# A change to a kernel

A Trainium2 kernel in raw Bass. Each change is traced through the code before it is run; then its result is given, and at the end why.

## The inputs

From the reference program:

~~~python
D_MODEL = 1024
BATCH = 1
SEQ = 256
DEPTH = 2
N_HEADS = 8
N_KV_HEADS = 2
HEAD_DIM = 64
GQA_GROUP = N_HEADS // N_KV_HEADS
ATTN_WIDTH = N_HEADS * HEAD_DIM
KV_WIDTH = N_KV_HEADS * HEAD_DIM
WINDOW = 128
BLOCK = 128
ROPE_THETA = 500000.0
ROT_DIM = HEAD_DIM // 4
POOL_SIZES = (2, 4, 8, 16)
POOL_WIDTH = D_MODEL // 2
POOL_GROUP = POOL_WIDTH // len(POOL_SIZES)
N_BRANCHES = 2
IN_WIDTH = ATTN_WIDTH + 2 * KV_WIDTH + POOL_WIDTH + N_BRANCHES * D_MODEL
D_FF = 2816
EPS = 1e-6
SSD_D_INNER = D_MODEL
SSD_HEADDIM = 64
SSD_HEADS = SSD_D_INNER // SSD_HEADDIM
SSD_GROUPS = 2
SSD_HPG = SSD_HEADS // SSD_GROUPS
SSD_STATE = 128
SSD_CONV = 4
SSD_CHUNK = 128
SSD_CONV_DIM = SSD_D_INNER + 2 * SSD_GROUPS * SSD_STATE
RET_HEADS = 4
RET_QK_DIM = 128
RET_HEAD_V = D_MODEL // RET_HEADS
RET_CHUNK = 128
ROPE_BASE = 10000.0
ATT_Q_HEADS = 16
ATT_KV_HEADS = 2
ATT_GROUP = ATT_Q_HEADS // ATT_KV_HEADS
ATT_HEAD_DIM = D_MODEL // ATT_Q_HEADS
ATT_BLOCK = 128
REL_BUCKETS = 32
def setup_inputs(seed=0):
    out = dict(first_inputs(seed))
    for name, value in second_inputs(seed + 1).items():
        if name != "x":
            out[name + "_2"] = value
    return out
def setup_inputs(seed=0):
    import zlib
    import numpy as np
    out = dict(_drawn_inputs(seed))
    spreads = {}
    factors = {'b_gate': 5.766, 'attn_sink': 8.0, 'attn_sinks_2': 6.973}
    for name, (base, spread) in spreads.items():
        noise = np.random.default_rng([zlib.crc32(name.encode()), seed]).standard_normal(out[name].shape)
        drawn = base * np.exp(spread * noise) if base else spread * noise
        out[name] = __import__('jax').numpy.asarray(drawn.astype(out[name].dtype))
    for name, factor in factors.items():
        out[name] = (out[name] * factor).astype(out[name].dtype)
    return out
~~~

## The kernel

This version passes the check below. Parts that the changes do not touch are left out, as marked.

~~~python
from contextlib import ExitStack
import numpy as np
import concourse.bass as bass
from concourse import mybir
ALU = mybir.AluOpType
ACT = mybir.ActivationFunctionType
AX = mybir.AxisListType
F32 = mybir.dt.float32
F32R = mybir.dt.float32r
ds = bass.ds
P = 128
EPS = 1e-6
SLOTS = 4
# ... lines 14 to 29 left out
    def use(self, name, i=0):
        return self.at[name, i]
MIXER_UNITS = (21, 56)
WORK = (
    [("pool", 2), ("mixp", 2), ("qkT", 3), ("scores00", 4), ("scores01", 4), ("probsT00", 4), ("probsT01", 4),
# ... lines 35 to 41 stand in the diff
    [("turn_r", 4), ("turn_s", 4), ("turn_y", 4)],
)
CHUNKS = (
    [("q", (0,)), ("kv", (1,)), ("p", (0,)), ("gate", (1, 0, 1)), ("pv0", (0,)), ("gate_b", (1,)), ("br_p", (1, 1)),
     ("br_a", (0, 1))],
# ... lines 47 to 51 left out
def tables(depth):
    def every(of):
        return [[((b, l, name), n) for name, n in of[b]] for b in range(2) for l in range(depth)]
    norms = []
    for b in range(2):
        for l in range(depth):
# ... lines 58 to 63 left out
        if not b:
            norms.append(((b, depth - 1, "final"), 2))
    chunks = Table(2, every(CHUNKS))
    last = {}
    for b in range(2):
        for l in range(depth):
# ... lines 70 to 72 left out
        last=last,
        work=Table(4, every(WORK)),
# ... lines 75 to 80 left out
def build(nc, a):
    depth, dm, d_ff = a["ffn1_w1"].shape
# ... lines 83 to 89 left out
    first_unit, n = {}, 0
    for b, l, name in stages:
        first_unit[b, l, name] = n
# ... lines 93 to 101 left out
    with ExitStack() as ctx:
        def sb(name, shape, dt=F32):
            return ctx.enter_context(nc.sbuf_tensor(name, shape, dt))
        def sem(name):
            return ctx.enter_context(nc.semaphore(name))
# ... lines 107 to 114 left out
        after = nc.alloc_sbuf_tensor_at("after", [P, 16, 2, P], F32, offset=nc.sbuf_base - 2 * kd * 2 * P * 4)
        ident = sb("ident", [P, P])
        field = sb("field", [P, 14400])
# ... lines 118 to 120 left out
        causal = sb("causal", [P, 3 * P])
# ... lines 122 to 150 left out
        wide_work = ctx.enter_context(nc.psum_tensor("work", [P, 4, 512], F32))
        work = [wide_work[:, i, :] for i in range(4)]
        acc = [ctx.enter_context(nc.psum_tensor(f"acc{i}", [P, 512], F32)) for i in range(4)]
        def view(at, *shape):
# ... lines 155 to 157 left out
            return field[:, at:at + n].rearrange(f"p ({' '.join(names)}) -> p {' '.join(names)}",
                                                 **dict(zip(names, shape)))
        A = dict(
# ... lines 161 to 180 left out
        S = dict(rows=view(2048, 2, 1536), padded=view(5120, 12, 2 * P + 3), z=view(2048, 2, dm), cb=view(4096, 2, 3 * P),
                 conv=lambda t: view(11776 + 256 * t if t < 10 else 9216 + 256 * (t - 10), 2 * P),
                 skip=view(7168, 2, dm), xdt=view(5120, 2, dm), gate=view(9728, 2, dm), seg=view(11776, 6, 2 * P), scaled=view(13312, dm),
                 y=view(7168, 2, dm))
        heads16 = lambda at: sm[:, at:at + 32].rearrange("p (r h) -> p r h", r=2)
# ... lines 186 to 191 stand in the diff
        ret_var, ret_rstd = sm[:, 448:456], sm[:, 456:464]
        top = sm[:, 0:16].rearrange("p (r h) -> p r h", r=2)
        minus_top = sm[:, 16:32].rearrange("p (r h) -> p r h", r=2)
        total = sm[:, 32:48].rearrange("p (r h) -> p r h", r=2)
        sink_e = sm[:, 48:64].rearrange("p (r h) -> p r h", r=2)
# ... lines 197 to 200 left out
        unit_used = [sem(f"unit_used{s}") for s in range(SLOTS)]
        work_filled = [sem(f"work_filled{i}") for i in range(4)]
        work_read = [sem(f"work_read{i}") for i in range(4)]
# ... lines 204 to 214 left out
        blk_loaded = sem("blk_loaded")
# ... lines 216 to 233 left out
        ret_rstd_ready = sem("ret_rstd_ready")
        ret_ready = sem("ret_ready")
        dt_abs_ready = sem("dt_abs_ready")
        dt_exp_ready = sem("dt_exp_ready")
        da_ready = sem("da_ready")
# ... lines 239 to 245 stand in the diff
        y_done = sem("y_done")
        y_ready = sem("y_ready")
        h_ready = sem("h_ready")
        h_added = sem("h_added")
        half_summed = sem("half_summed")
# ... lines 251 to 270 left out
        hidden_turned = sem("hidden_turned")
        hidden_hi = sem("hidden_hi")
        hidden_split = sem("hidden_split")
        post_scaled = sem("post_scaled")
        exponent_set = sem("exponent_set")
# ... lines 276 to 283 stand in the diff
            return short.get(pos, UNIT)
        def raw_count(pos):
            return pos % RAWS, pos // RAWS + 1
        def used_count(pos, r=1):
            slot, n = unit_count(pos)
            return slot, n * 2 + (r + 1)
# ... lines 290 to 297 left out
        def half_count(stage, r):
            block, l, name = stages[stage]
            if name == "m":
                slot, n = used_count(first_unit[stages[stage + 1]] - 2, r)
                return unit_used[slot], n
            return half_summed, 2 * (2 * (depth * block + l) + (name == "f2")) + r + 1
# ... lines 304 to 311 left out
        def ffn_count(block, l, name, per):
            return per * (2 * (depth * block + l) + (name == "f2"))
# ... lines 314 to 316 left out
        def ffn_index(block, l, name):
            return 2 * (depth * block + l) + (name == "f2")
# ... lines 319 to 331 left out
        def _(sp):
            def load(pos, parts):
                at, _ = raw_count(pos)
                if pos >= RAWS:
                    slot, n = used_count(pos - RAWS)
                    sp.wait_ge(unit_used[slot], n)
# ... lines 338 to 355 left out
            def small(block, l, name):
# ... lines 357 to 359 left out
                if name == "f2":
                    sp.dma_start(vec[:, 0:8], a["gain1"][l + (depth * block + 1)]).then_inc(gain1_loaded, 16)
# ... lines 362 to 370 left out
            def mixer_small(block, l):
                if not block:
                    for dst, src in ((band, "band"), (window, "window")):
                        sp.dma_start(dst, a[src]).then_inc(blk_loaded, 16)
                    sp.dma_start(pool_w, a["pool_w"][l].rearrange("g c d -> c g d")) \
                        .then_inc(blk_loaded, 16)
# ... lines 377 to 466 left out
            def constants(j):
                if j:
                    return
                sp.dma_start(field[0:32, 4096:4112], a["rel_bias_2"]).then_inc(consts_loaded, 16)
                sp.dma_start(field[0:32, 4200:4584], a["one_hot"]).then_inc(consts_loaded, 16)
                sp.dma_start(field[0:16, 4600:4984], a["unseen"]).then_inc(consts_loaded, 16)
                sp.dma_start(causal[:, :], a["causal"]).then_inc(consts_loaded, 16)
# ... lines 474 to 476 left out
            def second_block(j):
                if j == 1:
                    for dst, src in ((decay, a["decay"]), (rope2, a["rope2"])):
                        sp.dma_start(dst, src).then_inc(blk_loaded, 16)
                    sp.wait_ge(scratch_stored, 16 * PIECES)
                if 2 <= j < 6:
                    g = j - 2
                    sp.dma_start(rel_bias[:, 4 * g:4 * g + 4, :],
                                 bass.AP(a["scratch"].tensor, P - 1 + 4 * g * 3 * P * P,
                                         [[3 * P - 1, P], [3 * P * P, 4], [1, 2 * P]])) \
                        .then_inc(blk_loaded, 16)
# ... lines 488 to 499 left out
        def _(pool):
# ... lines 501 to 521 left out
            for block in range(2):
                for l in range(depth):
                    for name in ("f1", "m", "f2"):
# ... lines 525 to 528 left out
                                inverse(0, l, 0, r)
                        if block and name == "m":
                            inverse(1, l, 0, 0)
                            pool.wait_ge(ret_var_ready, l + 1)
                            nc.gpsimd.tensor_tensor(ret_rstd, ret_var, minus_half[:, :], ALU.pow) \
# ... lines 534 to 547 stand in the diff
                        if block:
                            for r in range(2):
                                mean_scale(block, l, "post_" + name, r)
                if not block:
                    for r in range(2):
                        mean_scale(0, depth - 1, "final", r)
        @block_.tensor
        def _(pe):
            for s in range(SLOTS):
                pe.sem_inc(unit_used[s], 2)
# ... lines 558 to 569 left out
            def turn(block, l, name, src, pairs, wait):
                for i in pairs:
                    bank, n = count("work", block, l, name, i)
                    wait(i)
                    pe.wait_ge(work_read[bank], n)
                    transposes(bank, src, 2 * i * P).then_inc(work_filled[bank], 1)
            def turned(block, l, name, i):
                bank, n = count("work", block, l, name, i)
                pe.wait_ge(work_read[bank], n + 1)
# ... lines 579 to 591 left out
            def first_chunk(stage, pos, out, early=lambda: None):
                turn_at = 4 if not stage else 7 if stages[stage] == (1, 0, "f1") else 6
                for r in range(2):
                    for q in range(2):
# ... lines 596 to 609 left out
                        last.then_inc(unit_used[slot], 1)
            def ffn(block, name, l):
# ... lines 612 to 615 left out
                def gate_up_turned(pos, step, q):
                    slot, n = unit_count(pos + q)
                    pe.wait_ge(unit_split[slot], n + 1)
                    for s in range(2):
# ... lines 620 to 635 left out
                        last.then_inc(unit_used[slot], 1)
                def gate_up_rows(pos, q, r):
# ... lines 638 to 645 left out
                    last.then_inc(unit_used[slot], 1)
# ... lines 647 to 673 left out
                def down(pos, step, r, k0=0, first=False, end=False):
# ... lines 675 to 680 left out
                    down_part(pos, r, 1, k0, first, end).then_inc(unit_used[slot], 1)
# ... lines 682 to 720 left out
                down_part(u + 3 * steps - 1, 1, 1, 2, end=True).then_inc(unit_used[slot], 1)
                if at == 2:
                    turn_h(stage + 1, 0)
            def part(block, l, name, i, q, pos, r, x, kts=4, cols=512, units=2, turn_name=None):
# ... lines 725 to 735 left out
                last.then_inc(unit_used[slot], 1)
# ... lines 737 to 740 left out
            def project_out(block, l, pos):
                def rows(c, q, r, turn_name=None):
# ... lines 743 to 753 left out
                    last.then_inc(unit_used[slot], 1)
# ... lines 755 to 764 left out
            def fill(block, l, name, i=0):
                bank, n = count("work", block, l, name, i)
                pe.wait_ge(work_read[bank], n)
                return work[bank], work_filled[bank]
# ... lines 769 to 782 left out
            def probs_turned(block, l, g, r, e):
                nk = key_tiles(block, r)
                for hp in range(4):
                    bank, filled = fill(block, l, f"probsT{g}{r}", hp)
# ... lines 787 to 791 left out
                    last.then_inc(filled, 1)
# ... lines 793 to 808 left out
            def turn_mixed(block, l, c):
                turn(block, l, "turn_y", mixed2 if block else A["gate"][0], (2 * c, 2 * c + 1), lambda i: pe.wait_ge(
                    mixed_ready, events(block, l, (4, 4), 2 * c + 2)))
            def mixer1(l):
# ... lines 813 to 826 left out
                pe.wait_ge(blk_loaded, events(0, l, (48, 48), 48))
                pair, n = chunk_count(0, l, "p")
                pe.wait_ge(chunk_read[pair], n)
                for i in range(2):
                    bank, filled = fill(0, l, "pool", i)
# ... lines 832 to 837 left out
                    last.then_inc(filled, 1)
                rows("gate", 0, 1, 0)
                for i in range(2):
                    bank, filled = fill(0, l, "mixp", i)
# ... lines 842 to 845 left out
                    last.then_inc(filled, 1)
                rows("gate", 0, 1, 1)
                pe.wait_ge(rows_ready, events(0, l, ROWS, 1))
                for i in range(3):
                    bank, n = count("work", 0, l, "qkT", i)
                    pe.wait_ge(work_read[bank], n)
                    src, c = (A["qk"], 2 * i * P) if i < 2 else (A["kk"].rearrange("p r g n -> p r (g n)"), 0)
                    transposes(bank, src, c).then_inc(work_filled[bank], 1)
# ... lines 854 to 878 left out
            def mixer2(l):
# ... lines 880 to 883 left out
                def transposed(name, src, tiles, k0=0):
                    for i in range(tiles // 2):
                        bank, n = count("work", 1, l, name, k0 + i)
                        pe.wait_ge(work_read[bank], n)
                        transposes(bank, src, 2 * i * P).then_inc(work_filled[bank], 1)
# ... lines 889 to 903 left out
                for i in range(4):
                    bank, filled = fill(1, l, "decay", i)
# ... lines 906 to 908 left out
                    nc.tensor.matmul(bank[:, 2 * P:3 * P], R["qT"][:, 4 + i, P:2 * P], R["qT"][:, i, P:2 * P],
                                     start=True, stop=True).then_inc(filled, 1)
# ... lines 911 to 932 left out
                for i in range(4):
                    r, hp = divmod(i, 2)
                    bank, filled = fill(1, l, "ret", i)
                    for s in range(2):
                        hd = 2 * hp + s
                        turned(1, l, "decay", hd)
                        v = slice(hd * 256, hd * 256 + 256)
                        last = nc.tensor.matmul(bank[:, s * 256:(s + 1) * 256], R["w"][:, hd, r * P:(r + 1) * P],
                                                R["v"][:, 0, v], start=True, stop=not r)
                        if r:
                            last = nc.tensor.matmul(bank[:, s * 256:(s + 1) * 256], R["w"][:, hd, 2 * P:3 * P],
                                                    R["v"][:, 1, v], start=False, stop=True)
                    last.then_inc(filled, 1)
# ... lines 946 to 969 left out
                both("gate_a1", 0, 1, 28)
                chunk("xbc", 0, 30)
                chunk("xbc", 1, 32)
                chunk("xbc", 2, 34)
# ... lines 974 to 980 stand in the diff
                        bank, n = count("work", 1, l, "xbcT", i)
                        pe.wait_ge(work_read[bank], n)
                        transposes(bank, S["rows"], 2 * i * P).then_inc(work_filled[bank], 1)
                pe.wait_ge(out_split, l + 1)
# ... lines 985 to 994 left out
                def turn_xs(c):
                    pe.wait_ge(xc_ready, 3 * l + c + 1)
                    for r in range(2):
                        bank, filled = fill(1, l, "xsT", 2 * c + r)
                        for t in range(4):
                            last = nc.tensor.transpose(bank[:, t * P:(t + 1) * P],
                                                       S["conv"](4 * c + t)[:, r * P:(r + 1) * P], ident[:, :])
                        last.then_inc(filled, 1)
# ... lines 1003 to 1006 left out
                pe.wait_ge(xc_ready, 3 * l + 3)
                for g in range(2):
                    b, c = S["conv"](8 + g), S["conv"](10 + g)
                    bank, filled = fill(1, l, "cb", g)
# ... lines 1011 to 1023 stand in the diff
                        bank, filled = fill(1, l, "mid", g)
                        nc.tensor.matmul(bank[:, :], S["cb"][:, g, 2 * P:3 * P], S["scaled"][:, g * 512:(g + 1) * 512],
                                         start=True, stop=True).then_inc(filled, 1)
                def weigh(hd):
                    pair, n = count("chunks", 1, l, "ys", hd // 8)
                    if hd % 8 == 0:
                        pe.wait_ge(chunk_read[pair], n * 2)
                    pe.wait_ge(seg_ready, l * 16 + (hd + 1))
                    c, v = (hd % 8) * 64, slice(hd * 64, hd * 64 + 64)
                    w = S["seg"][:, hd % 6, :]
# ... lines 1034 to 1058 stand in the diff
                chunk("br_s", 0, 48, yt, "turn_s")
                both("br_s", 1, 0, 50, yt)
                turn_mixed(1, l, 0)
                both("br_s", 1, 1, 50, yt)
                project_out(1, l, m + 52)
            for block in range(2):
                for l in range(0, depth):
# ... lines 1066 to 1069 left out
        def _(act):
            def split(pos):
# ... lines 1072 to 1076 left out
                act.wait_ge(unit_used[slot], n * 2)
# ... lines 1078 to 1086 left out
            def turn_hi(block, l, name, pairs, dst, k0, scale):
                for i in pairs:
                    bank, n = count("work", block, l, name, i)
                    act.wait_ge(work_filled[bank], n)
# ... lines 1091 to 1103 left out
            def square_out(stage, pos, r):
                slot, n = used_count(pos, r)
                summed, m = half_count(stage, r)
                for c in range(2):
                    if c:
                        act.wait_ge(unit_used[slot], n)
# ... lines 1110 to 1131 left out
            def silu(u, j, r):
                slot, n = used_count(u + 3 * j if j else u + 1, r)
                act.wait_ge(unit_used[slot], n)
                nc.scalar.activation(act_gate[:, r, :], work[2 + r][:, 0:NARROW], ACT.Silu,
                                     scale=rs[:, r:r + 1]).then_inc(silu_ready, 1)
            def enter(stage, end=None):
# ... lines 1138 to 1145 left out
                if name == "f1":
                    act.wait_ge(gain1_loaded, l * 16 + (16 + 16 * depth * block))
                if name == "m":
                    act.wait_ge(vec_loaded, 32 * (depth * block + l) + 32)
# ... lines 1150 to 1183 left out
            def ffn(block, name, l):
# ... lines 1185 to 1199 left out
                def copy_part(dst, step, s, copied):
                    slot, n = used_count(u + 3 * step, s)
                    act.wait_ge(unit_used[slot], n)
# ... lines 1203 to 1248 left out
            def take(block, l, name, i, pos, parts, func=ACT.Copy):
                pair, _ = count("chunks", block, l, name, i)
                for r in range(2):
                    slot, n = used_count(pos, r)
                    act.wait_ge(unit_used[slot], n)
# ... lines 1254 to 1256 left out
            def copy_bank(block, l, name, i, dst):
                bank, n = count("work", block, l, name, i)
                act.wait_ge(work_filled[bank], n)
                nc.scalar.copy(dst, work[bank][:, :].rearrange("p (t n) -> p t n", t=2)).then_inc(work_read[bank], 1)
# ... lines 1261 to 1288 left out
            def copy_probs(block, l, g, r, e):
                n = 2 * P * key_tiles(block, r)
                for hp in range(4):
                    bank, m = count("work", block, l, f"probsT{g}{r}", hp)
                    act.wait_ge(work_filled[bank], m)
                    nc.scalar.copy(e(g, r, hp).rearrange("p s n -> p (s n)"), work[bank][:, 0:n]).then_inc(work_read[bank], 1)
# ... lines 1295 to 1339 left out
            def mixer2(l):
# ... lines 1341 to 1377 left out
                nc.scalar.activation(a_exp, row[:, 16:32], ACT.Exp).then_inc(dt_exp_ready, 1)
# ... lines 1379 to 1408 left out
                slot, n = used_count(m + 25)
                act.wait_ge(unit_used[slot], n)
# ... lines 1411 to 1420 left out
                rows("xbc", 0, 31, S["rows"])
                through(37)
                rows("xbc", 1, 33, S["rows"])
                through(39)
                rows("xbc", 2, 35, S["rows"])
                through(40)
                def take_xbc(i):
                    bank, n = count("work", 1, l, "xbcT", i)
                    act.wait_ge(work_filled[bank], n)
                    for t in range(2):
                        w = vec[:, 88 + 2 * i + t:89 + 2 * i + t]
                        nc.scalar.activation(S["conv"](2 * i + t), work[bank][:, t * 256:(t + 1) * 256], ACT.Copy, scale=w)
                    nc.scalar.copy(S["padded"][:, 2 * i:2 * i + 2, 3:2 * P + 3],
                                   work[bank][:, :].rearrange("p (t n) -> p t n", t=2)).then_inc(work_read[bank], 1)
                act.wait_ge(padded_ready, l + 1)
# ... lines 1436 to 1444 stand in the diff
                        last = nc.scalar.activation(S["conv"](t), S["conv"](t), ACT.Silu, bias=vec[:, 40 + t:41 + t])
                    last.then_inc(xc_ready, 1)
                conv_silu(0)
                through(44)
                rows("z", 0, 41, S["z"], ACT.Silu)
                through(45)
                conv_silu(1)
                through(46)
                conv_silu(2)
# ... lines 1454 to 1465 stand in the diff
                decays(range(0, 3))
                through(47)
                decays(range(3, 6))
                decays(range(6, 9))
# ... lines 1470 to 1473 left out
                gate(1, l, "gate_s", 0, S["gate"][:, :, 0:512], 8)
# ... lines 1475 to 1477 left out
                turn_hi(1, l, "turn_s", range(4), yt_hi, 0, [gain("s") + t for t in range(kd)])
                squares(S["y"], 6, field[:, 2048:3072].bitcast(mybir.dt.bfloat16))
                through(51)
                gate(1, l, "gate_s", 1, S["gate"][:, :, 512:1024], 10)
                through(54)
                turn_hi(1, l, "turn_y", range(2), yt_hi, 0, 0.5)
                through(55)
                turn_hi(1, l, "turn_y", range(2, 4), yt_hi, 0, 0.5)
                through(57)
                enter(number[1, l, "f2"], "post")
            for block in range(2):
                for l in range(0, depth):
# ... lines 1490 to 1493 left out
        def _(dve):
# ... lines 1495 to 1497 left out
            for i in range(4):
                dve.sem_inc(work_read[i], 1)
            for i in range(2):
                dve.sem_inc(chunk_read[i], 2)
            def split(pos):
# ... lines 1503 to 1508 left out
                nc.vector.tensor_tensor(w_lo[:, at, 0:n], raw[:, at, 0:n], w_hi[:, slot, 0:n].bitcast(F32),
                                        ALU.subtract).then_inc(unit_split[slot], 1)
            def split_half(pos, i):
                c = slice(i * UNIT // 2, (i + 1) * UNIT // 2)
                dve.wait_ge(hi_split[pos] if i else first_hi, 1 if i else pos + 1)
                nc.vector.tensor_tensor(w_lo[:, pos, c], raw[:, pos, c], w_hi[:, pos, c].bitcast(F32),
                                        ALU.subtract).then_inc(unit_split[pos] if i else first_split, 1)
            def turn_lo(block, l, name, pairs, hi, lo, k0, scale):
                for i in pairs:
# ... lines 1518 to 1525 left out
                    last.then_inc(work_read[bank], 1)
# ... lines 1527 to 1537 left out
            def summed(stage, pos, r, c):
                slot, n = used_count(pos, r)
                half_sem, m = half_count(stage, r)
                if c:
                    dve.wait_ge(unit_used[slot], n)
# ... lines 1543 to 1570 left out
            def norm_final(r):
                n = norm_count(0, depth - 1, "final", r)
                dve.wait_ge(squared, squared_count(0, depth - 1, "final", r))
# ... lines 1574 to 1584 left out
            def enter(stage, end=None, by=0.5):
                block, l, name = stages[stage]
                u = first_unit[block, l, name]
                if name == "f1":
                    dve.wait_ge(gain1_loaded, l * 16 + (16 + 16 * depth * block))
                if name == "m":
                    dve.wait_ge(vec_loaded, 32 * (depth * block + l) + 32)
# ... lines 1592 to 1625 left out
            def ffn(block, name, l):
# ... lines 1627 to 1630 left out
                def hidden_halves():
                    dve.wait_ge(hidden_hi, steps_before + 1)
                    nc.vector.tensor_tensor(yt_lo[:, 2:4, :], acc[3][:, :].rearrange("p (t n) -> p t n", t=2),
                                            yt_hi[:, 2:4, :].bitcast(F32), ALU.subtract).then_inc(hidden_split, 1)
# ... lines 1635 to 1646 left out
                def hidden_low(step):
                    dve.wait_ge(hidden_hi, steps_before + (step + 1))
                    k = hidden_slot(step)
                    nc.vector.tensor_tensor(yt_lo[:, k:k + 2, :], hid_t, yt_hi[:, k:k + 2, :].bitcast(F32),
                                            ALU.subtract).then_inc(hidden_split, 1)
                def hidden_row(r):
                    dve.wait_ge(hidden_hi, steps_before + (steps + r))
                    k = slice(r * P, (r + 1) * P)
                    nc.vector.tensor_tensor(yt_lo[:, 2:4, k], work[r][:, 0:2 * P].rearrange("p (t n) -> p t n", t=2),
                                            yt_hi[:, 2:4, k].bitcast(F32), ALU.subtract).then_inc(hidden_split, 1)
# ... lines 1657 to 1697 left out
            def add_bias(block, l, name, i, pos, g, slot_, c, rows=range(2)):
                pair, _ = count("chunks", block, l, name, i)
                for r in rows:
                    slot, n = used_count(pos, r)
                    dve.wait_ge(unit_used[slot], n)
# ... lines 1703 to 1710 left out
            def mask_scores(block, l, g, r, e, by_head, sink):
                cols = P * key_tiles(block, r)
                for hp in range(4):
                    bank, n = count("work", block, l, f"scores{g}{r}", hp)
                    dve.wait_ge(work_filled[bank], n)
                    piece = e(g, r, hp)[:, :, 0:cols]
                    nc.vector.scalar_tensor_tensor(
                        piece, work[bank][:, :].rearrange("p (s n) -> p s n", s=2)[:, :, 0:cols], 64 ** -0.5,
                        by_head(r, slice(4 * (hp // 2) + hp % 2, 4 * (hp // 2) + hp % 2 + 3, 2)), ALU.mult, ALU.add).then_inc(work_read[bank], 1)
                    dve.wait_ge(work_read[bank], n + 1)
# ... lines 1721 to 1726 left out
                nc.vector.tensor_tensor(sink_e[:, r, :], sink, top[:, r, :], ALU.subtract).then_inc(tops_ready, 1)
# ... lines 1728 to 1735 left out
            def gated(block, l, name, c, pos, g, k, rows=range(2)):
                pair, _ = count("chunks", block, l, name, c)
                dve.wait_ge(gate_ready, events(block, l, GATES, k))
                for r in rows:
                    slot, n = used_count(pos, r)
                    dve.wait_ge(unit_used[slot], n)
# ... lines 1742 to 1744 left out
            def mixer1(l):
# ... lines 1746 to 1759 left out
                heads = [A["qk"][:, r, :].rearrange("p (h d) -> p h d", d=64) for r in range(2)]
# ... lines 1761 to 1778 left out
                dve.wait_ge(blk_loaded, events(0, l, (48, 48), 48))
# ... lines 1780 to 1806 left out
            def mixer2(l):
# ... lines 1808 to 1817 left out
                tt, stt, ts = nc.vector.tensor_tensor, nc.vector.scalar_tensor_tensor, nc.vector.tensor_scalar
                through(6)
                dve.wait_ge(blk_loaded, 48 * depth + 96)
# ... lines 1821 to 1843 left out
                stt(dt_abs, dt_x, -1.0, dt_x, ALU.mult, ALU.max).then_inc(dt_abs_ready, 1)
                through(11)
                bank, n = count("work", 1, l, "rqkT", 3)
                dve.wait_ge(work_filled[bank], n)
                place_k(B["kk"], lambda r: B["k"][:, r, :]).then_inc(rows_ready, 1)
                through(12)
                for i in range(4):
                    bank, n = count("work", 1, l, "decay", i)
                    dve.wait_ge(work_filled[bank], n)
                    tt(R["w"][:, i, 0:2 * P], work[bank][:, 0:2 * P], decay[:, i, :], ALU.mult)
                    tt(R["w"][:, i, 2 * P:3 * P], work[bank][:, 2 * P:3 * P], decay[:, i, 0:P], ALU.mult) \
                        .then_inc(work_read[bank], 1)
# ... lines 1856 to 1861 left out
                for i in range(4):
                    bank, n = count("work", 1, l, "ret", i)
                    dve.wait_ge(work_filled[bank], n)
# ... lines 1865 to 1870 left out
                ts(ret_var, mv[:, :, 1], EPS, None, ALU.add).then_inc(ret_var_ready, 1)
                for i in range(4):
                    r, hp = divmod(i, 2)
                    bank, n = count("work", 1, l, "ret", i)
                    for s in range(2):
                        hd = 2 * hp + s
                        last = ts(R["v"][:, r, hd * 256:(hd + 1) * 256], work[bank][:, s * 256:(s + 1) * 256],
                                  mv[:, 2 * i + s, 0:1], None, ALU.subtract)
                    last.then_inc(work_read[bank], 1)
# ... lines 1880 to 1884 left out
                for i in range(4):
                    bank, n = count("work", 1, l, "ret", i)
                    dve.wait_ge(work_read[bank], n + 1)
# ... lines 1888 to 1915 left out
                tt(yt_lo[:, 0:4, :], B["oT"], yt_hi[:, 0:4, :].bitcast(F32), ALU.subtract).then_inc(out_split, 1)
# ... lines 1917 to 1920 left out
                nc.vector.memset(S["padded"][:, :, 0:3], 0.0).then_inc(padded_ready, 1)
                through(35)
                dve.wait_ge(dt_exp_ready, l + 1)
                mark(ts(dt_z, dt_e, 2.0, None, ALU.add))
# ... lines 1925 to 1927 left out
                mark(tt(dt_z, dt_z, dt_e, ALU.mult))
                settle()
                mark(tt(dt_z2, dt_z, dt_z, ALU.mult))
                settle()
                mark(ts(dt_q, dt_z2, 1.0 / 17, None, ALU.mult))
                settle()
                for k in range(15, 1, -2):
                    mark(stt(dt_q, dt_q, 1.0 / k, dt_z2, ALU.add, ALU.mult))
                    settle()
                mark(stt(dt_q, dt_q, 1.0, dt_z, ALU.add, ALU.mult))
                settle()
                mark(ts(dt, dt_x, 0.0, None, ALU.max))
                settle()
                mark(stt(dt, dt_q, 2.0, dt, ALU.mult, ALU.add))
                settle()
                stt(da, dt, -1.0, a_exp.unsqueeze(1).broadcast_to([P, 2, 16]), ALU.mult, ALU.mult).then_inc(da_ready, 1)
# ... lines 1944 to 1949 stand in the diff
                x, y = S["padded"], S["conv"]
                def convolve(g):
                    for i in (2 * g, 2 * g + 1):
                        bank, n = count("work", 1, l, "xbcT", i)
                        dve.wait_ge(work_read[bank], n + 1)
                    for tap in range(3):
                        for t in range(4 * g, 4 * g + 4):
                            w = vec[:, 52 + 12 * tap + t:53 + 12 * tap + t]
                            last = stt(y(t), x[:, t, tap:tap + 2 * P], w, y(t), ALU.mult, ALU.add)
# ... lines 1959 to 1963 left out
                def mix_a(c):
# ... lines 1965 to 1968 left out
                    mark(tt(g[0], g[0], g[1], ALU.add))
# ... lines 1970 to 1980 left out
                def rows_xs(c):
                    for r in range(2):
                        bank, n = count("work", 1, l, "xsT", 2 * c + r)
                        dve.wait_ge(work_filled[bank], n)
                        src = work[bank][:, :].rearrange("p (h d) -> p h d", h=8)
                        put = lambda k: S[k][:, r, c * 512:(c + 1) * 512].rearrange("p (h d) -> p h d", h=8)
                        by = lambda v: v.unsqueeze(2).broadcast_to([P, 8, 64])
                        mark(tt(put("xdt"), src, by(dt[:, r, 8 * c:8 * c + 8]), ALU.mult))
# ... lines 1989 to 1994 stand in the diff
                for g in range(2):
                    bank, n = count("work", 1, l, "cb", g)
                    dve.wait_ge(work_filled[bank], n)
                    if not g:
                        dve.wait_ge(work_filled[count("work", 1, l, "cb", 1)[0]], count("work", 1, l, "cb", 1)[1])
                    blocks = work[bank][:, 0:3 * P].rearrange("p (i q) -> p i q", i=3)[:, 0:3:2, :]
                    tt(S["cb"][:, g, 0:2 * P].rearrange("p (i q) -> p i q", i=2), blocks,
                       causal[:, 0:P].unsqueeze(1).broadcast_to([P, 2, P]), ALU.mult)
                    nc.vector.tensor_copy(S["cb"][:, g, 2 * P:3 * P], work[bank][:, P:2 * P]) \
                        .then_inc(work_read[bank], 1)
                by_head = lambda k, n: factors[:, k:k + n].unsqueeze(2).broadcast_to([P, n, 64])
                in_heads = lambda x: x.rearrange("p (h d) -> p h d", d=64)
                def carry(g):
                    bank, n = count("work", 1, l, "mid", g)
                    dve.wait_ge(work_filled[bank], n)
                    c = slice(g * 512, (g + 1) * 512)
                    tt(in_heads(S["scaled"][:, c]), in_heads(work[bank][:, :]), by_head(16 + 8 * g, 8), ALU.mult) \
                        .then_inc(work_read[bank], 1)
                    dve.wait_ge(work_read[bank], n + 1)
# ... lines 2014 to 2021 stand in the diff
                    pair, _ = count("chunks", 1, l, "ys", g)
                    c = slice(g * 512, (g + 1) * 512)
                    settle()
                    dve.wait_ge(y_done, l * 16 + 8 * (g + 1))
                    for r in range(2):
                        tt(S["y"][:, r, c], acc[2 * pair + r][:, :], S["skip"][:, r, c], ALU.add) \
                            .then_inc(chunk_read[pair], 1)
                def outputs(g):
# ... lines 2030 to 2036 left out
                    for r in range(2):
                        last = tt(S["y"][:, r, c], S["y"][:, r, c], S["z"][:, r, c], ALU.mult)
                    last.then_inc(y_ready, 1)
                through(46)
                for g in range(2):
                    bank, n = count("work", 1, l, "cb", g)
                    dve.wait_ge(work_read[bank], n + 1)
                dve.wait_ge(factors_ready, l + 1)
                settle()
                tt(in_heads(S["scaled"]), in_heads(S["xdt"][:, 0, :]), by_head(0, 16), ALU.mult) \
# ... lines 2047 to 2054 left out
                add_bias(1, l, "gate_s", 0, m + 45, S["gate"][:, :, 0:512], 0, 0, (0,))
                weights(range(6, 8))
                add_bias(1, l, "gate_s", 0, m + 45, S["gate"][:, :, 0:512], 0, 0, (1,))
# ... lines 2058 to 2067 left out
                ts(ms[:, 2:4], sq[:, 6:8], EPS, None, ALU.add).then_inc(mean_ready, 1)
# ... lines 2069 to 2075 left out
                for c in range(2):
                    pair, _ = count("chunks", 1, l, "br_s", c)
                    for r in range(2):
                        slot, n = used_count(m + 49 + 2 * c, r)
                        dve.wait_ge(unit_used[slot], n)
# ... lines 2081 to 2085 left out
                    for r in range(2):
                        g = [x[:, r, c * half:(c + 1) * half] for x in (mixed2, gs)]
                        tt(g[0], g[0], g[1], ALU.add).then_inc(mixed_ready, 1)
# ... lines 2089 to 2105 left out
        return np.ascontiguousarray(both.reshape(2, P, 2, n).transpose(1, 0, 2, 3), dtype=f)
# ... lines 2107 to 2130 left out
def kernel(**inputs):
# ... lines 2132 to 2134 left out
    depth = x["ffn1_w1"].shape[0]
# ... lines 2136 to 2155 left out
    aps = {n: nc.dram_tensor(f"{n}_dram", v.shape, mybir.dt.from_np(v.dtype), kind="ExternalInput").ap()
           for n, v in arrays.items()}
    aps["out"] = nc.dram_tensor("out_dram", x["x"].shape, F32, kind="ExternalOutput").ap()
    aps["scratch"] = nc.dram_tensor("scratch_dram", (16, P, 3 * P), F32, kind="Internal").ap()
# ... lines 2160 to 2162 left out
~~~

## The check

Each version is built for the chip and then run in the instruction-level simulator with its race detector on. The run must end, and the outputs must be finite and agree with the reference within bounds. A version can fail by a data race, a semaphore race, a deadlock, NaN or inf, wrong values, a read of memory that it has not written, or a refusal by the build. The simulator fills memory that was never written with NaN and refuses most reads of bytes that still belong to an earlier tile.

## Change 1, to the kernel above

~~~diff
--- before.py
+++ after.py
@@ -35,7 +35,7 @@
      ("turn_y", 4)],
     [("rqkT", 4), ("decay", 4), ("qkT", 5), ("scores00", 4), ("ret", 4), ("probsT00", 4), ("scores01", 4), ("turn_r", 4),
      ("probsT01", 4), ("scores10", 4), ("scores11", 4), ("probsT10", 4), ("probsT11", 4),
-     ("acs", 1), ("xbcT", 6), ("xsT", 4), ("cb", 2), ("seg", 6), ("mid", 2), ("seg_late", 10), ("turn_s", 4), ("turn_y", 4)],
+     ("acs", 1), ("xbcT", 6), ("xsT", 4), ("cb", 2), ("mid", 2), ("turn_s", 4), ("turn_y", 4)],
 )
 SPLITS = (
     [("mixp", 2), ("turn_y", 4)],
@@ -186,6 +186,8 @@
         dt_x, dt_e, dt_z, dt_z2, dt_q, dt, da = (heads16(96 + 32 * i) for i in range(7))
         dt_abs = heads16(480)
         factors = sm[:, 320:352]
+        starts = heads16(224)
+        sums = field[0:16, 8256:8512]
         a_exp = sm[:, 352:368]
         bn = sm[:, 384:432].rearrange("p (i n) -> p i n", i=8)
         mv = sm[:, 432:448].rearrange("p (i n) -> p i n", i=8)
@@ -239,7 +241,11 @@
         padded_ready = sem("padded_ready")
         conv_ready = sem("conv_ready")
         xc_ready = sem("xc_ready")
+        sums_ready = sem("sums_ready")
+        sums_stored = sem("sums_stored")
+        sums_loaded = [sem(f"sums_loaded{i}") for i in range(4)]
         after_ready = sem("after_ready")
+        decay_ready = sem("decay_ready")
         factors_ready = sem("factors_ready")
         scaled_ready = sem("scaled_ready")
         seg_ready = sem("seg_ready")
@@ -276,8 +282,6 @@
         stored = sem("stored")
         def count(kind, block, l, name, i=0):
             return T[kind].use((block, l, name), i)
-        def seg_use(hd):
-            return ("seg", hd) if hd < 6 else ("seg_late", hd - 6)
         def unit_count(pos):
             return pos % SLOTS, pos // SLOTS + 1
         def width(pos):
@@ -534,14 +538,14 @@
                                 .then_inc(ret_rstd_ready, 1)
                             for g, r in ((0, 1), (1, 0), (1, 1)):
                                 inverse(1, l, g, r)
-                            pool.wait_ge(da_ready, l + 1)
-                            slot, n = used_count(first_unit[1, l, "m"] + 39)
-                            pool.wait_ge(unit_used[slot], n)
+                            pool.wait_ge(sums_ready, l + 1)
                             for hd in range(16):
-                                nc.gpsimd.tensor_tensor(after[:, hd, :, :],
-                                                        causal[:, 2 * P:3 * P].unsqueeze(1).broadcast_to([P, 2, P]),
-                                                        da[:, :, hd:hd + 1].broadcast_to([P, 2, P]), ALU.mult) \
-                                    .then_inc(after_ready, 1)
+                                if hd % 4 == 0:
+                                    pool.wait_ge(sums_loaded[hd // 4], 16 * (l + 1))
+                                for r in range(2):
+                                    last = nc.gpsimd.tensor_scalar(after[:, hd, r, :], after[:, hd, r, :],
+                                                                   starts[:, r, hd:hd + 1], 0.0, ALU.subtract, ALU.min)
+                                last.then_inc(after_ready, 1)
                             pool.wait_ge(mean_ready, mean_count(1, l, "s"))
                             nc.gpsimd.tensor_tensor(rp[:, :], ms[:, 2:4], minus_half[:, 0:2], ALU.pow) \
                                 .then_inc(rs_ready, 1)
@@ -974,7 +978,9 @@
                 pe.wait_ge(da_ready, l + 1)
                 bank, filled = fill(1, l, "acs")
                 nc.tensor.matmul(bank[:, 0:16], causal[:, 2 * P:3 * P], da[:, 0, :], start=True, stop=True)
-                nc.tensor.matmul(bank[:, 16:32], causal[:, 0:P], da[:, 1, :], start=True, stop=True) \
+                nc.tensor.matmul(bank[:, 16:32], causal[:, 0:P], da[:, 1, :], start=True, stop=True)
+                nc.tensor.matmul(bank[0:16, 32:32 + P], da[:, 0, :], causal[:, 2 * P:3 * P], start=True, stop=True)
+                nc.tensor.matmul(bank[0:16, 32 + P:32 + 2 * P], da[:, 1, :], causal[:, 0:P], start=True, stop=True) \
                     .then_inc(filled, 1)
                 def turn_xbc(pairs):
                     for i in pairs:
@@ -1011,13 +1017,6 @@
                     nc.tensor.matmul(bank[:, 0:2 * P], b[:, 0:P], c, start=True, stop=True)
                     nc.tensor.matmul(bank[:, 2 * P:3 * P], b[:, P:2 * P], c[:, P:2 * P], start=True, stop=True) \
                         .then_inc(filled, 1)
-                def segment(hd):
-                    bank, filled = fill(1, l, *seg_use(hd))
-                    pe.wait_ge(after_ready, l * 16 + (hd + 1))
-                    past = causal[:, 0:P]
-                    nc.tensor.matmul(bank[:, 0:P], after[:, hd, 0, :], past, start=True, stop=True)
-                    nc.tensor.matmul(bank[:, P:2 * P], after[:, hd, 1, :], past, start=True, stop=True) \
-                        .then_inc(filled, 1)
                 def carried():
                     pe.wait_ge(scaled_ready, l + 1)
                     for g in range(2):
@@ -1034,25 +1033,21 @@
                     nc.tensor.matmul(acc[2 * pair][:, c:c + 64], w[:, 0:P], S["xdt"][:, 0, v], start=True, stop=True)
                     nc.tensor.matmul(acc[2 * pair + 1][:, c:c + 64], w[:, P:2 * P], S["xdt"][:, 1, v], start=True,
                                      stop=True).then_inc(y_done, 1)
-                def heads(weighed, begun):
-                    for hd in weighed:
+                def heads(hds):
+                    for hd in hds:
                         weigh(hd)
-                    for hd in begun:
-                        segment(hd)
-                heads((), range(0, 3))
                 half("gate_s", 0, 0, 44, 0)
-                heads((), range(3, 6))
                 half("gate_s", 0, 0, 44, 1)
                 carried()
-                heads(range(0, 3), range(6, 9))
+                heads(range(0, 3))
                 half("gate_s", 0, 1, 44, 0)
-                heads(range(3, 6), range(9, 12))
+                heads(range(3, 6))
                 half("gate_s", 0, 1, 44, 1)
-                heads(range(6, 8), range(12, 14))
+                heads(range(6, 8))
                 half("gate_s", 1, 0, 46, 0)
-                heads(range(8, 11), range(14, 16))
+                heads(range(8, 11))
                 half("gate_s", 1, 0, 46, 1)
-                heads(range(11, 16), ())
+                heads(range(11, 16))
                 half("gate_s", 1, 1, 46, 0)
                 turn(1, l, "turn_s", S["y"], range(4), lambda i: pe.wait_ge(y_ready, 2 * l + (1 + i // 2)))
                 half("gate_s", 1, 1, 46, 1)
@@ -1436,9 +1431,20 @@
                 for i in range(4):
                     take_xbc(i)
                 through(41)
+                act.wait_ge(sums_ready, l + 1)
+                act.wait_ge(blk_loaded, 48 * depth + 96)
+                act.dma_start(bass.AP(a["scratch"].tensor, 0, [[2 * P, 16], [1, 2 * P]]), sums) \
+                    .then_inc(sums_stored, 16)
                 for i in range(4, 6):
                     take_xbc(i)
                 through(43)
+                act.wait_ge(sums_stored, 16 * (l + 1))
+                slot, n = used_count(m + 39)
+                act.wait_ge(unit_used[slot], n)
+                for i in range(4):
+                    act.dma_start(after[:, 4 * i:4 * i + 4, :, :],
+                                  bass.AP(a["scratch"].tensor, 8 * P * i, [[0, P], [2 * P, 4], [P, 2], [1, P]])) \
+                        .then_inc(sums_loaded[i], 16)
                 def conv_silu(g):
                     act.wait_ge(conv_ready, 3 * l + g + 1)
                     for t in range(4 * g, 4 * g + 4):
@@ -1454,12 +1460,11 @@
                 rows("z", 1, 43, S["z"], ACT.Silu)
                 def decays(hds):
                     for hd in hds:
-                        bank, n = count("work", 1, l, *seg_use(hd))
-                        act.wait_ge(work_filled[bank], n)
+                        act.wait_ge(after_ready, l * 16 + (hd + 1))
                         if hd >= 6:
                             act.wait_ge(y_done, l * 16 + (hd - 5))
-                        w = S["seg"][:, hd % 6, :]
-                        nc.scalar.activation(w, work[bank][:, 0:2 * P], ACT.Exp).then_inc(work_read[bank], 1)
+                        w = S["seg"][:, hd % 6, :].rearrange("p (r q) -> p r q", r=2)
+                        nc.scalar.activation(w, after[:, hd, :, :], ACT.Exp).then_inc(decay_ready, 1)
                 bank, n = count("work", 1, l, "acs")
                 act.wait_ge(work_read[bank], n + 1)
                 nc.scalar.activation(factors, factors, ACT.Exp).then_inc(factors_ready, 1)
@@ -1944,6 +1949,10 @@
                 through(39)
                 bank, n = count("work", 1, l, "acs")
                 dve.wait_ge(work_filled[bank], n)
+                ts(sums[:, 0:P], work[bank][0:16, 32:32 + P], -1.0, None, ALU.mult)
+                nc.vector.tensor_copy(sums[:, P:2 * P], work[bank][0:16, 32 + P:32 + 2 * P])
+                ts(starts[:, 0, :], work[bank][:, 0:16], -1.0, None, ALU.mult)
+                nc.vector.tensor_copy(starts[:, 1, :], work[bank][:, 16:32]).then_inc(sums_ready, 1)
                 nc.vector.tensor_copy(factors, work[bank][:, 0:32]).then_inc(work_read[bank], 1)
                 dve.wait_ge(work_read[bank], n + 1)
                 through(40)
@@ -1989,6 +1998,7 @@
                         tt(put("skip"), src, by(row[:, 32 + 8 * c:40 + 8 * c]), ALU.mult).then_inc(work_read[bank], 1)
                 settle()
                 dve.wait_ge(conv_ready, 3 * l + 3)
+                dve.wait_ge(sums_stored, 16 * (l + 1))
                 rows_xs(0)
                 through(45)
                 rows_xs(1)
@@ -2014,8 +2024,7 @@
                     mark(tt(S["skip"][:, 1, c], S["skip"][:, 1, c], S["scaled"][:, c], ALU.add))
                 def weights(hds):
                     for hd in hds:
-                        bank, n = count("work", 1, l, *seg_use(hd))
-                        dve.wait_ge(work_read[bank], n + 1)
+                        dve.wait_ge(decay_ready, l * 16 + (hd + 1))
                         w = S["seg"][:, hd % 6, :]
                         tt(w, w, S["cb"][:, hd // 8, 0:2 * P], ALU.mult).then_inc(seg_ready, 1)
                 def skipped(g):
~~~

### Trace

1. The diff, in order.
   - WORK for block 1 loses `("seg", 6)` and `("seg_late", 10)`; `mid` now follows `cb`.
   - New views: `starts = heads16(224)` (sm 224..255) and `sums = field[0:16, 8256:8512]`.
   - New semaphores: `sums_ready`, `sums_stored`, four `sums_loaded`, `decay_ready`. `seg_use` goes.
   - Pool: 16 multiplies into `after` become 32 in-place subtract/min ops. The waits on `da_ready` and unit m+39 go; `sums_ready` and `sums_loaded` waits come.
   - PE: two matmuls join `acs`, into bank[0:16, 32:288]. `segment` and its fills go.
   - ACT: one store of `sums` to scratch and four broadcast loads into `after`. `decays` reads `after` instead of a work bank.
   - DVE: four small writes before `factors`, a `sums_stored` wait before `rows_xs(0)`, and `weights` waits on `decay_ready`.

2. Does the algebra hold? The old value at [m, n] was the sum over p of `causal[p,2P+m]*da[p]*causal[p,n]`. The first factor selects p after m and the second p up to n, so the result is cum(n)-cum(m), or 0 when n<m. This reading of the masks fits how `acs` uses them.
   - For r=0, `sums` is -suffix(n) and `starts` is -suffix(m); their difference is cum(n)-cum(m).
   - For r=1 it is cum(n)-cum(m) directly.
   - `da` is never positive, so n<m gives a value of at least 0, which `min 0.0` turns into 0. The values agree.

3. New matmul operands: lhsT `da[:, 0, :]` is [128,16] and rhs is [128,128], so the output is [16,128] at columns 32..159, then 160..287. Both lie inside one 512-column bank. Each is a complete single-matmul group. A later `start=True` clears accumulate bits but not data, as the Trainium skill's PSUM page states, so columns 0..31 survive.

4. Bank tables. Counting from acs=0: xbcT 1..6, xsT 7..10, cb 11..12, mid 13..14, turn_s 15..18, turn_y 19..22. Sixteen uses were removed, so `turn_s` and `turn_y` keep their residue mod 4.
   - mid 0 (13) reuses the bank of 9 (xsT 2), read in `rows_xs(1)`, which precedes `through(46)` on DVE.
   - turn_s 0 (15) reuses the bank of 11 (cb 0), read before that as well.
   - PE fills in table order, so no cycle arises here.

5. `starts` takes the bytes of `dt_q` (224..255). The last reader of `dt_q` is `stt(dt, dt_q, 2.0, dt, ...)`, followed by `settle()` before `da`. The new writes come later on DVE. Pool reads them after `sums_ready`. In the next layer, `after_ready` to ACT, then `decay_ready` to DVE, precede the rewrite.

6. `sums` spans 8256..8511. `padded` ends at 5120+12*259=8228, so it is clear. `skip` spans 7168..9215 and overlaps; its writer is `rows_xs`, now behind `dve.wait_ge(sums_stored, 16 * (l + 1))`. Earlier tenants of those columns (the retention and attention views) are in left-out lines.

7. Scratch. The store goes to hd*256 + r*128 + q, and load i starts at 8*128*i = 1024i, which is head 4i: 0, 1024, 2048, 3072. The earlier DRAM readers are the four rel_bias loads. They raise `blk_loaded` to 48*depth+32+64, exactly the count ACT waits for. The loads follow `sums_stored`. The next layer's store follows `sums_ready`, which is downstream of all four `sums_loaded` waits. DRAM accesses are ordered, and each load has its own semaphore.

8. `after` is 16 KiB placed over earlier storage. The loads wait for `used_count(m + 39)`, the wait Pool used to hold. If the underlying storage is the yt pair, later rewrites must follow the exponentials: ACT's own `turn_hi` comes after a wait for `y_ready` at 2l+2, which DVE raises only once it has waited on all 16 `decay_ready` counts. Pool's in-place writes precede ACT's reads through `after_ready`. That question closes.

9. Could ACT stall? `take_xbc(3)` uses position 4, the acs bank, which PE refills only after DVE has read acs, so `sums_ready` has already been raised. Heads 6 and up wait `y_done` hd-5: head 6 needs weigh(0), head 15 needs weigh(9). PE reaches those through `seg_ready` from earlier heads. No deadlock appears.

10. Waits that left with `segment`: `decays` used to do `act.wait_ge(work_filled[bank], n)` on a PE increment issued after the whole of `turn_xs` and `cb`. Did that wait also guard memory? `S["seg"]` is view(11776, 6, 256), columns 11776..13311. `S["conv"](t)` is 11776+256t for t<10. Seg slots 0..5 are therefore exactly conv 0..5.

11. PE reads conv(4c+t) in `turn_xs(c)`: conv 0..3 for c=0, conv 4..7 for c=1. ACT writes conv 0..2 in `decays(range(0, 3))` and conv 3..5 in `decays(range(3, 6))`. The new gate is `after_ready` alone: Pool after `sums_loaded` and `sums_ready`, in turn from ACT's DMAs and DVE's acs read. None of these comes after an xsT transpose.

12. Does another ACT wait order it? Before `decays`: `conv_silu(2)` waits `conv_ready` (DVE `convolve`, before `rows_xs`); `rows("z", 1, 43, ...)` waits for unit m+43; the `acs` read is older. `through(47)` needs slot 47-4=43, the same unit. The strongest PE point is therefore z's last unit. `rows_xs` does wait on xsT fills, but it signals nothing that ACT awaits before heads 0..5.

13. Where `turn_xs(1)` stands relative to unit 43 on PE lies in the four left-out lines after its definition. Its printed wait is `xc_ready` 3l+2, raised by `conv_silu(1)`. If it follows the z chunk, ACT's write for head 4 (column 12800) and the read of conv(4) at the same columns are unordered. No printed line closes this. The later `cb` reads conv 8..11 only, which seg does not touch.

14. Pool's new op has a pointer scalar [P,1] and an immediate, all in SBUF, and touches no PSUM. ACT's 3-D input and output both have shape [128,2,128]. Both are legal.

15. Weighing: values, scratch, banks and progress hold. The exposed place is `nc.scalar.activation(w, after[:, hd, :, :], ACT.Exp)`, overwriting conv 0..5 after the PE-fed wait that protected them was removed. The forecast is a data race between ACT's seg writes and PE's transposes of conv. The remaining doubt is the unseen PE order around unit 43, which could order them by accident.

Verdict before the run: it fails with a data race (chance of passing: 38 in 100).

### Result

The version passed the check. It also gave the right result on a Trainium2 chip.

## Why change 1 passed

A near version produced NaN or inf:

~~~text
NonfiniteError: dt.float32@after_50_set:[[4096, 128], [1, 256]]_acted has 5338 nonfinite elements, 16.290283203125%
~~~

From that version to this one:

~~~diff
--- before.py
+++ after.py
@@ -543,7 +543,8 @@
                                 if hd % 4 == 0:
                                     pool.wait_ge(sums_loaded[hd // 4], 16 * (l + 1))
-                                nc.gpsimd.tensor_tensor(after[:, hd, :, :], after[:, hd, :, :],
-                                                        starts[:, :, hd:hd + 1].broadcast_to([P, 2, P]), ALU.subtract) \
-                                    .then_inc(after_ready, 1)
+                                for r in range(2):
+                                    last = nc.gpsimd.tensor_scalar(after[:, hd, r, :], after[:, hd, r, :],
+                                                                   starts[:, r, hd:hd + 1], 0.0, ALU.subtract, ALU.min)
+                                last.then_inc(after_ready, 1)
                             pool.wait_ge(mean_ready, mean_count(1, l, "s"))
                             nc.gpsimd.tensor_tensor(rp[:, :], ms[:, 2:4], minus_half[:, 0:2], ALU.pow) \
@@ -2026,5 +2027,5 @@
                         dve.wait_ge(decay_ready, l * 16 + (hd + 1))
                         w = S["seg"][:, hd % 6, :]
-                        stt(w, w, 1.0, S["cb"][:, hd // 8, 0:2 * P], ALU.min, ALU.mult).then_inc(seg_ready, 1)
+                        tt(w, w, S["cb"][:, hd // 8, 0:2 * P], ALU.mult).then_inc(seg_ready, 1)
                 def skipped(g):
                     pair, _ = count("chunks", 1, l, "ys", g)
~~~

The easiest place to break was the exponent. The old `segment` matmuls multiplied two causal masks, so entries with n<m were 0 before `ACT.Exp`. The new difference of running sums has no mask: for n<m it is positive and grows with the distance. `starts[:, r, hd:hd + 1], 0.0, ALU.subtract, ALU.min)` caps it at 0, so the exponential is at most 1. For n>=m the difference is not positive and the cap changes nothing beyond rounding. `S["cb"]`, multiplied by `causal` in its diagonal blocks, then removes the n<m entries.

The near version left out that `ALU.min` and clamped with `ALU.min` at 1.0 after the exponential. Its message names `after` read as `[[4096, 128], [1, 256]]`, which is one head's slice of a row of 16*2*128 = 4096 elements, and `_acted`. 5338 of 128*256 = 32768 is the stated 16.29%. Those are exponentials that overflowed, met before `weights` could clamp them. Which head it was is not printed. The deciding rule, that a nonfinite activation result fails, comes from the message. By arithmetic the later clamp would make inf 1 and the zeroed `cb` would drop it; no chip run of that version is shown.

The trace in hindsight. Steps 10 to 13 and 15 turned a lost wait into a forecast. The overlap is real: `view(11776, 6, 2 * P)` lies on conv 0..5. But step 12 itself found a remaining wait, `rows("z", 1, 43, ...)`, ahead of `decays`, and matmuls complete in program order on PE, so any `turn_xs` issued before that unit's last matmul is ordered. Step 13 had only "If it follows the z chunk" and step 15 ranked that assumption first, with no printed line showing such an order. ACT's own order, `conv_silu(1)` before `through(46)` and the z rows of unit 43 after it, leaves room for PE to do `turn_xs(1)` before unit 43. The race detector reported no race in the passing version.

Step 2 derived `min 0.0` only as an algebraic match. It did not ask how large the positive differences become or that the exponential comes next, so the real risk was not named as one.

To carry over. When masked sums feeding an exponential are replaced by differences of running sums, check that the entries a later mask will drop are capped before the exponential, since a cap after it leaves a nonfinite intermediate.
